# A change to a kernel

A Trainium2 kernel in Tile for eight cores. Each change is traced through the code before it is run; then its result is given, and at the end why.

## The inputs

From the reference program:

~~~python
D_MODEL = 1024
BATCH = 1
SEQ = 256
DEPTH = 2
D_PLE = 256
D_POOL = 512
D_CONV = D_MODEL - D_POOL
POOL_WINDOWS = (2, 4, 8, 16)
N_POOL_GROUPS = len(POOL_WINDOWS)
POOL_GROUP_DIM = D_POOL // N_POOL_GROUPS
CONV_WIDTH = 31
D_IN_PROJ = D_POOL + 2 * D_CONV
D_FF_DENSE = 2816
N_EXPERTS = 8
TOP_K = 2
D_FF_EXPERT = 3584
N_DENSE = (DEPTH + 1) // 2
N_MOE = DEPTH // 2
DEEPNORM_ALPHA = (2.0 * DEPTH) ** 0.25
DEEPNORM_BETA = (8.0 * DEPTH) ** -0.25
LN_EPS = 1e-5
kernel_name = "hybrid_pool_conformer_moe_deepnorm"
_drawn_inputs = setup_float32
def setup_float32(seed: int = 0) -> dict:
    key = jax.random.key(0)
    ks = iter(jax.random.split(key, 32))
    f32 = jnp.float32
    def nrm(shape, scale):
        return jax.random.normal(next(ks), shape, f32) * scale
    def gain(shape):
        return 1.0 + nrm(shape, 0.02)
    L = DEPTH
    return {
        "x": nrm((BATCH, SEQ, D_MODEL), 1.0),
        "p": nrm((DEPTH, BATCH, SEQ, D_PLE), 1.0),
        "w_in": nrm((L, D_MODEL, D_IN_PROJ), D_MODEL ** -0.5),
        "pool_w": nrm((L, N_POOL_GROUPS, POOL_GROUP_DIM, POOL_GROUP_DIM), POOL_GROUP_DIM ** -0.5),
        "pool_scale": gain((L, D_POOL)),
        "conv_w": nrm((L, CONV_WIDTH, D_CONV), CONV_WIDTH ** -0.5),
        "conv_b": nrm((L, D_CONV), 0.02),
        "conv_ln_g": gain((L, D_CONV)),
        "conv_ln_b": nrm((L, D_CONV), 0.02),
        "conv_pw": nrm((L, D_CONV, D_CONV), D_CONV ** -0.5),
        "w_out": nrm((L, D_MODEL, D_MODEL), DEEPNORM_BETA * D_MODEL ** -0.5),
        "ln1_g": gain((L, D_MODEL)),
        "ln1_b": nrm((L, D_MODEL), 0.02),
        "dense_w1": nrm((N_DENSE, D_MODEL, D_FF_DENSE), D_MODEL ** -0.5),
        "dense_w3": nrm((N_DENSE, D_MODEL, D_FF_DENSE), D_MODEL ** -0.5),
        "dense_w2": nrm((N_DENSE, D_FF_DENSE, D_MODEL), DEEPNORM_BETA * D_FF_DENSE ** -0.5),
        "router_w": nrm((N_MOE, D_MODEL, N_EXPERTS), D_MODEL ** -0.5),
        "exp_w1": nrm((N_MOE, N_EXPERTS, D_MODEL, D_FF_EXPERT), D_MODEL ** -0.5),
        "exp_w3": nrm((N_MOE, N_EXPERTS, D_MODEL, D_FF_EXPERT), D_MODEL ** -0.5),
        "exp_w2": nrm((N_MOE, N_EXPERTS, D_FF_EXPERT, D_MODEL), DEEPNORM_BETA * D_FF_EXPERT ** -0.5),
        "ln2_g": gain((L, D_MODEL)),
        "ln2_b": nrm((L, D_MODEL), 0.02),
        "ple_gate_w": nrm((L, D_MODEL, D_MODEL), D_MODEL ** -0.5),
        "ple_w": nrm((L, D_PLE, D_MODEL), DEEPNORM_BETA * D_PLE ** -0.5),
    }
def setup_float32(seed=0):
    import zlib
    import numpy as np
    out = dict(_drawn_inputs(seed))
    spreads = {}
    factors = {'pool_scale': 7.327, 'conv_b': 5.899, 'conv_ln_g': 7.109, 'conv_ln_b': 8.0}
    for name, (base, spread) in spreads.items():
        noise = np.random.default_rng([zlib.crc32(name.encode()), seed]).standard_normal(out[name].shape)
        drawn = base * np.exp(spread * noise) if base else spread * noise
        out[name] = __import__('jax').numpy.asarray(drawn.astype(out[name].dtype))
    for name, factor in factors.items():
        out[name] = (out[name] * factor).astype(out[name].dtype)
    return out
def setup_inputs():
    return {k: jnp.asarray(v).astype(jnp.bfloat16) for k, v in setup_float32(0).items()}
~~~

## The kernel

This version passes the check below. Lines that stand in the diff are not repeated here, as marked.

~~~python
import numpy as np
import ml_dtypes
from concourse import mybir
import concourse.bass as bass
ACT = mybir.ActivationFunctionType
OP = mybir.AluOpType
BF = mybir.dt.bfloat16
F32 = mybir.dt.float32
F32R = mybir.dt.float32r
AX = mybir.AxisListType
ALPHA = 4.0 ** 0.25
EPS = 1e-5
G = [list(range(8))]
def input_shard_spec():
    c = ("core_a", "core_b", "hbm")
    return {
        "pool_w": (None, ("core_a", "core_b"), None, "hbm"),
        "pool_scale": (None, c),
        "conv_w": (None, None, c),
        "conv_b": (None, c),
        "dense_w1": (None, None, c),
        "dense_w3": (None, None, c),
        "dense_w2": (None, c, None),
        "exp_w1": (None, c, None, None),
        "exp_w3": (None, c, None, None),
        "exp_w2": (None, c, None, None),
    }
def _consts():
    bf = ml_dtypes.bfloat16
    ident = np.eye(128, dtype=np.float32)
    band = np.zeros((4, 128, 2, 256), np.float32)
    for g, w in enumerate((2, 4, 8, 16)):
        m = np.zeros((256, 256), np.float32)
        for t in range(256):
            lo = max(0, t - w + 1)
            m[lo : t + 1, t] = 1.0 / min(t + 1, w)
            m[t, t] -= 1.0
        band[g] = m.reshape(2, 128, 256).transpose(1, 0, 2)
    tri = np.triu(np.ones((128, 128), np.float32), 1)
    iota = np.broadcast_to(np.arange(256, dtype=np.float32), (128, 256))
    misc = np.concatenate([ident, tri, iota], axis=1).astype(bf)
    return misc, band.astype(bf)
def kernel(tc, ins, outs):
    nc = tc.nc
    misc_np, band_np = _consts()
    misc_d = nc.inline_tensor(misc_np, name="c_misc")
    band_d = nc.inline_tensor(band_np, name="c_band")
# ... lines 48 to 53 stand in the diff
        d = nc.sync.dma_start(out=out, in_=in_)
        chain.append(d)
        return d
    def wload(out, in_):
# ... lines 58 to 63 stand in the diff
    with ExitStack() as es:
        cp = es.enter_context(tc.sbuf_pool(name="const", bufs=1))
        wp = es.enter_context(tc.sbuf_pool(name="wts", bufs=1))
        ap = es.enter_context(tc.sbuf_pool(name="act", bufs=1))
        a2 = es.enter_context(tc.sbuf_pool(name="act2", bufs=2))
        xp = es.enter_context(tc.sbuf_pool(name="xch", bufs=4))
# ... lines 70 to 79 stand in the diff
        tri = misc[:, 128:256]
        iota = misc[:, 256:512]
        win, winp = [None] * 2, [None] * 2
        def load_win(i, f):
            w = wp.tile([128, 8, 128], BF, name="win_vg", tag="win_vg")
            src = ins["w_in"][i].rearrange("(k p) c -> p k c", p=128)
            f(w[:, :, 0:64], src[:, :, bass.ds(pid * 64 + 512, 64)])
            f(w[:, :, 64:128], src[:, :, bass.ds(pid * 64 + 1024, 64)])
            wpl = wp.tile([128, 8, 128], BF, name="win_p", tag="win_p")
# ... lines 89 to 116 stand in the diff
            wload(t[:], ins["pool_w"][i, 0])
            plw[i] = t
            t = wp.tile([128, 8, 1024], BF, name="WM", tag="WM")
            wload(t[64:128, :, 0:512], ins["conv_pw"][i].rearrange("(r p) c -> p r c", p=64))
            srcw = ins["w_out"][i, 0:512].rearrange("(r p) c -> p r c", p=64)
            for h in range(2):
                wload(t[0:64, 4 * h : 4 * h + 4], srcw[:, 4 * h : 4 * h + 4])
            WM[i] = t
            t = wp.tile([128, 4, 1024], BF, name="WC", tag="WC")
            srcw = ins["w_out"][i, 512:1024].rearrange("(k p) c -> p k c", p=128)
            for h in range(2):
                wload(t[:, 2 * h : 2 * h + 2], srcw[:, 2 * h : 2 * h + 2])
            WC[i] = t
        load_mix(0)
        DN = wp.tile([128, 8704], BF, name="DN", tag="DN")
        dw1 = DN[:, 0:2816].rearrange("p (k c) -> p k c", k=8)
        dw3 = DN[:, 2816:5632].rearrange("p (k c) -> p k c", k=8)
        dw2 = DN[:, 5632:8704].rearrange("p (k c) -> p k c", k=3)
        wload(dw1, ins["dense_w1"][0].rearrange("(k p) c -> p k c", p=128))
        wload(dw3, ins["dense_w3"][0].rearrange("(k p) c -> p k c", p=128))
        wload(dw2[:, 0:2, :], ins["dense_w2"][0, 0:256].rearrange("(k p) c -> p k c", p=128))
        wload(dw2[0:96, 2, :], ins["dense_w2"][0, 256:352])
        def load_ple(i, tg, tp):
            g = wp.tile([128, 8, 1024], BF, name="gw", tag=tg)
            gsrc = ins["ple_gate_w"][i].rearrange("(k p) c -> p k c", p=128)
            for q in range(4):
                wload(g[:, 2 * q : 2 * q + 2], gsrc[:, 2 * q : 2 * q + 2])
            w = wp.tile([128, 2, 1024], BF, name="pw", tag=tp)
            wload(w[:], ins["ple_w"][i].rearrange("(k p) c -> p k c", p=128))
            return g, w
        ones512 = cp.tile([128, 128], BF, name="ones512")
        nc.vector.memset(ones512[:], 1.0 / 512)
        ones1024 = cp.tile([128, 128], BF, name="ones1024")
        nc.vector.memset(ones1024[:], 1.0 / 1024)
# ... lines 151 to 206 stand in the diff
                inc = cc.remote_dma_broadcast_einops(out, in_, remote_sem=recv, **kw)
                cc.wait_inc(recv, inc, acquire=[out])
        def coll_tok(out, in_):
            with tc.collective(replica_groups=G, shared_outs=[out], sems=1) as cc:
                (recv,) = cc.sems
                inc = 0
                for b in range(2):
                    inc += cc.remote_dma_broadcast_einops(
                        out[:, b], in_[16 * b : 16 * b + 16], remote_sem=recv, repeat="R j f -> S (R j) f"
                    )
                cc.wait_inc(recv, inc, acquire=[out])
        def own_tokens(X, dst):
            v = X[:].rearrange("p k (b r j) -> p k b r j", b=2, r=8)
            dv = dst[:].rearrange("p k (b j) -> p k b j", b=2)
            for b in range(2):
                nc.vector.tensor_copy(dv[:, :, b, :], v[:, :, b, bass.ds(pidv, 1), :].rearrange("p k o j -> p k (o j)"))
        def ln_tail(sl, z, T, g, b, out, tag):
# ... lines 224 to 248 stand in the diff
            nc.gpsimd.memset(V2[:, 0:30], 0.0)
            nc.gpsimd.memset(V2[64:128, 284:288], 0.0)
# ... lines 251 to 282 stand in the diff
            for r in range(8):
                nc.tensor.matmul(T[:, 1, :], ones512[64:128], sq[64:128, r, :], start=False, stop=(r == 7), skip_group_check=True)
            pm = pp.tile([128, 8, 32], F32, name="pm", tag="mm")
            for m in range(8):
                for r in range(8):
                    nc.tensor.matmul(
                        pm[:, m, :], WM[i][0:64, r, m * 128 : (m + 1) * 128], YA[0:64, r, :],
                        start=(m == 0 and r == 0), stop=False, skip_group_check=True,
                    )
            sn = ap.tile([128, 8, 32], F32, name="sn", tag="sn")
# ... lines 293 to 298 stand in the diff
                    nc.tensor.matmul(
                        pc[:, m, :], WM[i][64:128, r, m * 128 : (m + 1) * 128], s[64:128, r, :],
                        start=(m == 0 and r == 0), stop=(m == 3 and r == 7), skip_group_check=True,
                    )
            yv = ap.tile([128, 4, 32], BF, name="yv", tag="yv")
            nc.vector.tensor_copy(yv[:], pc[:])
            for m in range(8):
                for k in range(4):
                    nc.tensor.matmul(
                        pm[:, m, :], WC[i][:, k, m * 128 : (m + 1) * 128], yv[:, k, :],
                        start=False, stop=(m == 7 and k == 3), skip_group_check=True,
                    )
            return resid_ln(xo[:], pm[:], 0, i)
        def resid_ln(xf, pm, jn, i):
            z = ap.tile([128, 8, 32], F32, name="z", tag="z")
            nc.vector.scalar_tensor_tensor(z[:], xf, ALPHA, pm, OP.mult, OP.add)
            sq = ap.tile([128, 8, 32], BF, name="sq", tag="sq")
            nc.scalar.activation(sq[:], z[:], ACT.Square)
            zb = ap.tile([128, 8, 32], BF, name="zb", tag="zb")
            nc.vector.tensor_copy(zb[:], z[:])
            T = pp.tile([128, 2, 32], F32, name="T", tag="mm")
            for r in range(8):
                nc.tensor.matmul(T[:, 0, :], ones1024[:], zb[:, r, :], start=(r == 0), stop=False, skip_group_check=True)
            for r in range(8):
                nc.tensor.matmul(T[:, 1, :], ones1024[:], sq[:, r, :], start=False, stop=(r == 7), skip_group_check=True)
            xo = a2.tile([128, 8, 32], F32, name="xn", tag="xn")
            c0 = jn * 32 + i * 8
            ln_tail(slice(0, 128), z[:], T[:], VA[:, c0 : c0 + 8], VA[:, c0 + 16 : c0 + 24], xo[:], "r")
            xb = a2.tile([128, 8, 32], BF, name="xb", tag="xb")
            nc.scalar.copy(xb[:], xo[:])
# ... lines 329 to 334 stand in the diff
                nc.tensor.matmul(ps[:], ident, rc[:, r, :], start=(r == 0), stop=(r == 7))
# ... lines 336 to 342 stand in the diff
        coll(X1[:].rearrange("p r k t -> p r (k t)"), x1b[:].rearrange("p k t -> p (k t)"), repeat="R p f -> S p R f")
        h = ap.tile([128, 3, 256], BF, name="h", tag="hd")
        for m in range(3):
            mm = 128 if m < 2 else 96
            h13 = pp.tile([128, 2, 256], F32, name="h13", tag="mm")
            for j, w in enumerate((dw1, dw3)):
                for k in range(8):
                    nc.tensor.matmul(
                        h13[0:mm, j, :].rearrange("p (r t) -> p r t", r=8), w[:, k, m * 128 : m * 128 + mm], X1[:, :, k, :],
                        start=(k == 0), stop=(k == 7),
                    )
            sl = a2.tile([128, 256], F32, name="sl", tag="sl")
            nc.scalar.activation(sl[0:mm], h13[0:mm, 0, :], ACT.Silu)
            nc.vector.tensor_mul(h[0:mm, m, :], sl[0:mm], h13[0:mm, 1, :])
        def evac_pf(pf, pa, c2):
            o = pf[:].rearrange("p s (m t) -> p m s t", m=8)[:, 2 * c2 : 2 * c2 + 2]
            src = pa[:].rearrange("p j (s t) -> p j s t", s=8)
            if c2 % 2 == 0:
                nc.vector.tensor_copy(o, src)
            else:
                nc.scalar.copy(o, src)
        pf = xp.tile([128, 8, 256], BF, name="pf", tag="X")
        for c2 in range(4):
            pa = pp.tile([128, 2, 256], F32, name="pa", tag="mm")
            for j in range(2):
                c = c2 * 2 + j
                for m in range(3):
                    mm = 128 if m < 2 else 96
                    nc.tensor.matmul(pa[:, j, :], dw2[0:mm, m, c * 128 : (c + 1) * 128], h[0:mm, m, :], start=(m == 0), stop=(m == 2))
            evac_pf(pf, pa, c2)
        ew = []
        NB = 8
        def load_exp(c):
            a = ep.tile([128, 8, 256], BF, name="ew1", tag="ew1")
            b = ep.tile([128, 8, 256], BF, name="ew3", tag="ew3")
            e2 = ep.tile([128, 2, 1024], BF, name="ew2", tag="ew2")
            for t, n in ((a, "exp_w1"), (b, "exp_w3")):
                wload(t[:], ins[n][0, 0, :, c * 256 : (c + 1) * 256].rearrange("(k p) f -> p k f", p=128))
            wload(e2[:], ins["exp_w2"][0, 0, c * 256 : (c + 1) * 256, :].rearrange("(k p) f -> p k f", p=128))
            ew.append((a, b, e2))
        for c in range(4):
            load_exp(c)
        def ple(i, x2, x2b, gw, pw, out):
            pTo = ap.tile([128, 2, 32], BF, name="pTo", tag="pTo")
            own_tokens(pT[i], pTo)
            pq = pp.tile([128, 8, 32], F32, name="pq1", tag="mm")
            for m in range(8):
                for k in range(2):
                    nc.tensor.matmul(
                        pq[:, m, :], pw[:, k, m * 128 : (m + 1) * 128], pTo[:, k, :],
                        start=(m == 0 and k == 0), stop=(m == 7 and k == 1), skip_group_check=True,
                    )
            pg = pp.tile([128, 8, 32], F32, name="pg1", tag="mm")
            for m in range(8):
                for k in range(8):
                    nc.tensor.matmul(
                        pg[:, m, :], gw[:, k, m * 128 : (m + 1) * 128], x2b[:, k, :],
                        start=(m == 0 and k == 0), stop=(m == 7 and k == 7), skip_group_check=True,
                    )
            tg = ap.tile([128, 8, 32], F32, name="tg1", tag="tg")
            nc.scalar.activation(tg[:], pg[:], ACT.Tanh, scale=0.5)
            t2 = ap.tile([128, 8, 32], F32, name="t21", tag="t2")
            nc.vector.scalar_tensor_tensor(t2[:], tg[:], 1.0, pq[:], OP.add, OP.mult)
            nc.vector.tensor_add(out, x2[:], t2[:])
            return t2
        ps = reduce_scatter(pf)
        x2, x2b = resid_ln(x1[:], ps, 1, 0)
        x3b = ap.tile([128, 8, 32], BF, name="x3b", tag="x3b")
        t2 = ple(0, x2, x2b, gw0, pw0, x3b[:])
        x3 = ap.tile([128, 8, 32], F32, name="x3", tag="xo")
        nc.vector.tensor_add(x3[:], x2[:], t2[:])
        X3 = xp.tile([128, 8, 8, 32], BF, name="X3", tag="X")
        coll(X3[:].rearrange("p r k t -> p r (k t)"), x3b[:].rearrange("p k t -> p (k t)"), repeat="R p f -> S p R f")
        load_mix(1)
        for c in range(4, 6):
            load_exp(c)
# ... lines 419 to 430 stand in the diff
        pty = pp.tile([32, 8, 128], BF, name="pty", tag="mm")
# ... lines 432 to 441 stand in the diff
        i8 = ap.tile([32, 8], mybir.dt.uint32, name="i8", tag="i8")
        nc.vector.max(m8[:], L[:])
        nc.vector.max_index(i8[:], m8[:], L[:])
        i8f = ap.tile([32, 8], F32, name="i8f", tag="i8f")
        nc.vector.tensor_copy(i8f[:], i8[:])
        dm = ap.tile([32, 1], F32, name="dm", tag="dm")
        nc.vector.tensor_sub(dm[:], m8[:, 0:1], m8[:, 1:2])
        th = ap.tile([32, 1], F32, name="th", tag="th")
        nc.scalar.activation(th[:], dm[:], ACT.Tanh, scale=0.5)
        w12 = ap.tile([32, 2], F32, name="w12", tag="w12")
        nc.vector.tensor_scalar(w12[:, 0:1], th[:], 0.5, 0.5, OP.mult, OP.add)
        nc.vector.tensor_scalar(w12[:, 1:2], th[:], -0.5, 0.5, OP.mult, OP.add)
        ga = ap.tile([32, 8], F32, name="ga", tag="ga")
        gb = ap.tile([32, 8], F32, name="gb", tag="gb")
        nc.vector.tensor_scalar(ga[:], iota[0:32, 0:8], i8f[:, 0:1], w12[:, 0:1], OP.is_equal, OP.mult)
# ... lines 457 to 463 stand in the diff
        nc.vector.tensor_scalar(mk[:], gate[:], 0.0, None, OP.is_gt)
        mkb = ap.tile([128, 2], BF, name="mkb", tag="mkb")
        nc.vector.tensor_copy(mkb[:], mk[:])
        pr = pp.tile([128, 4], F32, name="pr", tag="mm")
        nc.tensor.matmul(pr[:, 2:3], onesb[:], mkb[:, 0:1], start=True, stop=False, skip_group_check=True)
        nc.tensor.matmul(pr[:, 2:3], onesb[:], mkb[:, 1:2], start=False, stop=False, skip_group_check=True)
# ... lines 470 to 513 stand in the diff
            h13 = hps[f % 3]
# ... lines 515 to 523 stand in the diff
        def down(f, hh):
            e2 = ew[f // 2][2]
            ff = f % 2
            for q in range(2):
                nc.tensor.matmul(
                    po[:, 0, q * 512 : (q + 1) * 512], hh[:, 0:128], e2[:, ff, q * 512 : (q + 1) * 512],
                    start=(f == 0), stop=(f == NF - 1), skip_group_check=True,
# ... lines 531 to 537 stand in the diff
        for f in range(NF):
            hh = up(f)
            if prev is not None:
                down(f - 1, prev)
                if f % 2 == 0 and (f - 1) // 2 + NB < 14:
                    load_exp((f - 1) // 2 + NB)
            prev = hh
        down(NF - 1, prev)
        ptS = pp.tile([128, 2, 256], BF, name="ptS", tag="mm")
        for jb in range(2):
            for b in range(2):
                nc.tensor.transpose(ptS[:, jb, b * 128 : (b + 1) * 128], Pg[:, b, jb * 128 : (jb + 1) * 128], ident)
        Sm = ap.tile([128, 2, 256], BF, name="Sm", tag="Sm")
        for jb in range(2):
            nc.scalar.copy(
                Sm[:, jb].rearrange("p (s b j) -> p b s j", s=8, b=2), ptS[:, jb].rearrange("p (b s j) -> p b s j", s=8, b=2)
            )
        O = xp.tile([128, 2, 1024], BF, name="O", tag="X")
        for jb in range(2):
            nc.vector.tensor_copy(O[:, jb, 0:512], po[:, jb, 0:512])
            nc.scalar.copy(O[:, jb, 512:1024], po[:, jb, 512:1024])
        pf = xp.tile([128, 8, 256], BF, name="pf2", tag="X")
        for c2 in range(4):
            pa = pp.tile([128, 2, 256], F32, name="pa2", tag="mm")
            for j in range(2):
                c = c2 * 2 + j
                for jb in range(2):
                    nc.tensor.matmul(pa[:, j, :], O[:, jb, c * 128 : (c + 1) * 128], Sm[:, jb, :], start=(jb == 0), stop=(jb == 1))
            evac_pf(pf, pa, c2)
        ps = reduce_scatter(pf)
        y2, y2b = resid_ln(y1[:], ps, 1, 1)
        y3b = ap.tile([128, 8, 32], BF, name="y3b", tag="x3b")
        ple(1, y2, y2b, gw1, pw1, y3b[:])
        pt = pp.tile([32, 8, 128], BF, name="ptf", tag="mm")
        for k in range(8):
            nc.tensor.transpose(pt[:, k, :], y3b[:, k, :], ident)
        ot = ap.tile([32, 8, 128], BF, name="ot", tag="yt")
        nc.scalar.copy(ot[:, 0:4], pt[:, 0:4])
        nc.vector.tensor_copy(ot[:, 4:8], pt[:, 4:8])
        OUT = xp.tile([128, 2, 1024], BF, name="OUT", tag="X")
        coll_tok(OUT[:], ot[:].rearrange("p k c -> p (k c)"))
        ov = outs[0][0].rearrange("(b p) c -> p b c", p=128)
        nc.sync.dma_start(out=ov[:, 0, :], in_=OUT[:, 0])
        nc.scalar.dma_start(out=ov[:, 1, :], in_=OUT[:, 1])
~~~

## The check

Each version is built for the chip and then run in the instruction-level simulator with its race detector on. The run must end, and the outputs must be finite and agree with the reference within bounds. A version can fail by a data race, a semaphore race, a deadlock, NaN or inf, wrong values, a read of memory that it has not written, or a refusal by the build. The simulator fills memory that was never written with NaN and refuses most reads of bytes that still belong to an earlier tile. Tile gives a tile its slot at its first write; tiles of one tag take their slots in the order in which the code first writes them, while other ready work may be reordered; a deadlock over slots is found when the kernel is built. The race detector takes semaphore waits and drains, with what follows from them, as order. Queue order serves between TensorE's matmuls and transposes, except in the row-tile case below; on another engine it does not order a compute instruction's write after an earlier compute instruction's read, whatever the distance. It also counts as data races, when nothing orders them, two engines on one PSUM bank and 32-partition quadrant, reads included; two matmuls from different row tiles of one tiling mode into one bank and quadrant; and two Pool instructions in which different Q7 cores both read or both write the same 16 partitions, the cores being counted from each operand's start partition. A wait on an engine's compute instruction covers its earlier compute instructions. Most reads of SBUF or PSUM bytes last written under another tensor's name are refused, padding included.

## Change 1, to the kernel above

~~~diff
--- before.py
+++ after.py
@@ -48,6 +48,7 @@
     pid = nc.sync.partition_id()
     pidv = nc.vector.partition_id()
     chain = []
+    gates = []
     DEPTH = 3
     SY = mybir.DependencyInfo(mybir.DependencyClass.Sync, mybir.DependencyReason.DATA)
     def load(out, in_):
@@ -58,6 +59,8 @@
         d = nc.sync.dma_start(out=out, in_=in_)
         if len(chain) >= DEPTH:
             tc.add_manual_dep(d.ins, chain[-DEPTH].ins.name, SY, reason="pace")
+        while gates:
+            tc.add_manual_dep(d.ins, gates.pop().ins.name, SY, reason="gate")
         chain.append(d)
         return d
     from contextlib import ExitStack
@@ -70,10 +73,11 @@
         ep = es.enter_context(tc.sbuf_pool(name="exp", bufs=8))
         pp = es.enter_context(tc.psum_pool(name="ps", bufs=4))
         acc_p = es.enter_context(tc.psum_pool(name="psacc", bufs=1))
+        nc.scalar.preload_act_table(ACT.Silu)
         x_nat = xp.tile([128, 2, 1024], BF, name="x_nat", tag="X")
         xv = ins["x"][0].rearrange("(b p) c -> p b c", p=128)
         misc = cp.tile([128, 512], BF, name="misc")
-        load(misc[:], misc_d[:, :])
+        nc.scalar.dma_start(out=misc[:], in_=misc_d[:, :])
         for b in range(2):
             load(x_nat[:, b, :], xv[:, b, :])
         ident = misc[:, 0:128]
@@ -89,28 +93,23 @@
             f(wpl[:], src[:, :, bass.ds((pid // 2) * 128, 128)])
             win[i], winp[i] = w, wpl
         load_win(0, load)
-        cw = cp.tile([16, 2, 128], BF, name="cw")
-        nc.vector.memset(cw[:], 0.0)
-        for i in range(2):
-            fl = ins["conv_w"][i].flatten()
-            nc.scalar.dma_start(out=cw[0:15, i, :], in_=fl[0 : 15 * 128].rearrange("(k f) -> k f", k=15))
-            nc.scalar.dma_start(out=cw[15:16, i, 0:64], in_=fl[15 * 128 : 31 * 64].unsqueeze(0))
+        cw = cp.tile([31, 2, 64], BF, name="cw")
+        nc.scalar.dma_start(out=cw[:], in_=ins["conv_w"].rearrange("i k c -> k i c"))
+        band = cp.tile([128, 2, 256], BF, name="band")
+        load(band[:], band_d[bass.ds(pid // 2, 1), :, :, :].rearrange("o p b t -> p (o b) t"))
         vecB = cp.tile([36, 128], BF, name="vecB")
-        nc.vector.memset(vecB[:], 0.0)
-        nc.scalar.dma_start(out=vecB[32:34, 0:64], in_=ins["conv_b"][:, :])
-        nc.scalar.dma_start(out=vecB[34:36, 0:64], in_=ins["pool_scale"][:, :])
+        nc.gpsimd.memset(vecB[:], 0.0)
+        nc.gpsimd.dma_start(out=vecB[32:34, 0:64], in_=ins["conv_b"][:, :])
+        nc.gpsimd.dma_start(out=vecB[34:36, 0:64], in_=ins["pool_scale"][:, :])
         for j, n in enumerate(("conv_ln_g", "conv_ln_b")):
-            nc.scalar.dma_start(out=vecB[16 * j : 16 * j + 16, 64:128], in_=ins[n].rearrange("i (r c) -> (i r) c", c=64))
+            nc.gpsimd.dma_start(out=vecB[16 * j : 16 * j + 16, 64:128], in_=ins[n].rearrange("i (r c) -> (i r) c", c=64))
         vecA = cp.tile([64, 128], BF, name="vecA")
         for j, n in enumerate(("ln1_g", "ln1_b", "ln2_g", "ln2_b")):
-            nc.scalar.dma_start(out=vecA[16 * j : 16 * j + 16, :], in_=ins[n].rearrange("i (k c) -> (i k) c", c=128))
+            nc.gpsimd.dma_start(out=vecA[16 * j : 16 * j + 16, :], in_=ins[n].rearrange("i (k c) -> (i k) c", c=128))
         p_nat = cp.tile([128, 2, 2, 256], BF, name="p_nat")
-        for i in range(2):
-            nc.scalar.dma_start(out=p_nat[:, i], in_=ins["p"][i, 0].rearrange("(b t) c -> t b c", t=128))
+        nc.gpsimd.dma_start(out=p_nat[:], in_=ins["p"][:, 0].rearrange("i (b t) c -> t i b c", t=128))
         rw8 = cp.tile([8, 128, 8], BF, name="rw8")
-        nc.scalar.dma_start(out=rw8[:], in_=ins["router_w"][0].rearrange("(k p) e -> k p e", p=128))
-        band = cp.tile([128, 2, 256], BF, name="band")
-        load(band[:], band_d[bass.ds(pid // 2, 1), :, :, :].rearrange("o p b t -> p (o b) t"))
+        nc.gpsimd.dma_start(out=rw8[:], in_=ins["router_w"][0].rearrange("(k p) e -> k p e", p=128))
         plw, WM, WC = [None] * 2, [None] * 2, [None] * 2
         def load_mix(i):
             t = wp.tile([128, 64], BF, name="plw", tag="plw")
@@ -151,56 +150,68 @@
         onesb = cp.tile([128, 128], BF, name="onesb")
         nc.vector.memset(onesb[:], 1.0)
         po = acc_p.tile([128, 2, 1024], F32, name="po")
-        nc.vector.memset(po[:, 1, :], 0.0)
+        sls = []
+        for q in range(3):
+            t = cp.tile([128, 256], F32, name=f"esl{q}")
+            nc.gpsimd.memset(t[:], 0.0)
+            sls.append(t)
+        I2 = cp.tile([128, 64], BF, name="I2")
+        nc.vector.tensor_add(I2[:], ident[:, 0:64], ident[:, 64:128])
+        wT = cp.tile([128, 2, 16], BF, name="wT")
+        nc.vector.memset(wT[:], 0.0)
+        D = []
+        def build_D(i, eng):
+            d = cp.tile([128, 16, 64], BF, name=f"D{i}")
+            eng.tensor_tensor(
+                d[:],
+                I2[:].unsqueeze(1).to_broadcast([128, 16, 64]),
+                wT[:, i, :].unsqueeze(2).to_broadcast([128, 16, 64]),
+                OP.mult,
+            )
+            D.append(d)
         X = xp.tile([128, 8, 256], BF, name="X0", tag="X")
         for q in range(4):
             pt = pp.tile([128, 2, 256], BF, name="pt", tag="mm")
-            for k2 in range(2):
-                for b in range(2):
+            for b in range(2):
+                for k2 in range(2):
                     k = q * 2 + k2
                     nc.tensor.transpose(pt[:, k2, b * 128 : (b + 1) * 128], x_nat[:, b, k * 128 : (k + 1) * 128], ident)
             if q % 2 == 0:
                 nc.vector.tensor_copy(X[:, 2 * q : 2 * q + 2, :], pt[:])
             else:
                 nc.scalar.copy(X[:, 2 * q : 2 * q + 2, :], pt[:])
-        pt = pp.tile([128, 64], BF, name="ptv", tag="mm")
-        nc.tensor.transpose(pt[:], vecA[:], ident[0:64, 0:64])
+        pt = pp.tile([64, 2, 32], BF, name="ptc", tag="mm")
+        for i in range(2):
+            nc.tensor.transpose(pt[:, i, 0:31], cw[:, i, :], ident[0:31, 0:31])
+        nc.scalar.mul(wT[0:64, :, :], pt[:].rearrange("p i (k o) -> p i k o", o=2)[:, :, :, 0], 0.5)
+        nc.scalar.mul(wT[64:128, :, 0:15], pt[:, :, 0:30].rearrange("p i (k o) -> p i k o", o=2)[:, :, :, 1], 0.5)
+        build_D(0, nc.vector)
         VA = cp.tile([128, 64], F32, name="VA")
-        nc.vector.tensor_copy(VA[:], pt[:])
-        pt = pp.tile([128, 36], BF, name="ptv", tag="mm")
-        nc.tensor.transpose(pt[:], vecB[:], ident[0:36, 0:36])
         VB = cp.tile([128, 36], F32, name="VB")
-        nc.vector.tensor_copy(VB[:], pt[:])
-        I2 = cp.tile([128, 64], BF, name="I2")
-        nc.vector.tensor_add(I2[:], ident[:, 0:64], ident[:, 64:128])
-        D = []
-        for i in range(2):
-            pt = pp.tile([128, 16], BF, name="ptc", tag="mm")
-            nc.tensor.transpose(pt[:], cw[:, i, :], ident[0:16, 0:16])
-            wT = cp.tile([128, 16], BF, name=f"wT{i}")
-            nc.scalar.mul(wT[:], pt[:], 0.5)
-            d = cp.tile([128, 16, 64], BF, name=f"D{i}")
-            nc.vector.tensor_tensor(
-                d[:],
-                I2[:].unsqueeze(1).to_broadcast([128, 16, 64]),
-                wT[:].unsqueeze(2).to_broadcast([128, 16, 64]),
-                OP.mult,
-            )
-            D.append(d)
         pT = []
-        for i in range(2):
-            pt = pp.tile([128, 2, 256], BF, name="ptp", tag="mm")
-            for k in range(2):
-                for b in range(2):
-                    nc.tensor.transpose(pt[:, k, b * 128 : (b + 1) * 128], p_nat[:, i, b, k * 128 : (k + 1) * 128], ident)
-            t = cp.tile([128, 2, 256], BF, name=f"pT{i}")
-            nc.scalar.mul(t[:], pt[:], 0.5)
-            pT.append(t)
-        pt = pp.tile([128, 8, 8], BF, name="ptr", tag="mm")
-        for e in range(8):
-            nc.tensor.transpose(pt[:, e, :], rw8[:, :, e], ident[0:8, 0:8])
         rwf = cp.tile([128, 8, 8], F32, name="rwf")
-        nc.vector.tensor_copy(rwf[:].rearrange("p k e -> p e k"), pt[:])
+        def params_b():
+            pt = pp.tile([128, 36], BF, name="ptv", tag="mm")
+            nc.tensor.transpose(pt[:], vecB[:], ident[0:36, 0:36])
+            nc.vector.tensor_copy(VB[:], pt[:])
+        def params():
+            pt = pp.tile([128, 64], BF, name="ptv", tag="mm")
+            nc.tensor.transpose(pt[:], vecA[:], ident[0:64, 0:64])
+            nc.vector.tensor_copy(VA[:], pt[:])
+            for i in range(2):
+                pt = pp.tile([128, 2, 256], BF, name="ptp", tag="mm")
+                for k in range(2):
+                    for b in range(2):
+                        nc.tensor.transpose(pt[:, k, b * 128 : (b + 1) * 128], p_nat[:, i, b, k * 128 : (k + 1) * 128], ident)
+                t = cp.tile([128, 2, 256], BF, name=f"pT{i}")
+                nc.scalar.mul(t[:], pt[:], 0.5)
+                pT.append(t)
+            pt = pp.tile([128, 8, 8], BF, name="ptr", tag="mm")
+            for e in range(8):
+                nc.tensor.transpose(pt[:, e, :], rw8[:, :, e], ident[0:8, 0:8])
+            nc.vector.tensor_copy(rwf[:].rearrange("p k e -> p e k"), pt[:])
+            build_D(1, nc.gpsimd)
+            nc.vector.memset(po[:, 1, :], 0.0)
         def coll(out, in_, **kw):
             with tc.collective(replica_groups=G, shared_outs=[out], sems=1) as cc:
                 (recv,) = cc.sems
@@ -224,25 +235,26 @@
             n_ = sl.stop - sl.start
             bt = lambda a: a.unsqueeze(1).to_broadcast([n_, 8, 32])
             bc = lambda a: a.unsqueeze(2).to_broadcast([n_, 8, 32])
-            mq = ap.tile([128, 2, 32], F32, name="mq", tag="mq")[sl]
-            nc.vector.tensor_copy(mq, T)
+            mm = ap.tile([128, 32], F32, name="mm", tag="mm")[sl]
+            nc.vector.tensor_copy(mm, T[:, 0, :])
             ve = ap.tile([128, 32], F32, name="ve", tag="ve")[sl]
-            nc.vector.tensor_mul(ve, mq[:, 0, :], mq[:, 0, :])
-            nc.vector.scalar_tensor_tensor(ve, mq[:, 1, :], EPS, ve, OP.add, OP.subtract)
+            nc.vector.tensor_mul(ve, mm, mm)
+            nc.vector.scalar_tensor_tensor(ve, T[:, 1, :], EPS, ve, OP.add, OP.subtract)
             nc.vector.tensor_scalar(ve, ve, EPS, None, OP.max)
             sd = ap.tile([128, 32], F32, name="sd", tag="sd")[sl]
             nc.scalar.activation(sd, ve, ACT.Sqrt)
+            nc.scalar.preload_act_table(ACT.Silu)
             nz = ap.tile([128, 8, 32], F32, name="nz", tag="nz")[sl]
-            nc.vector.tensor_sub(nz, z, bt(mq[:, 0, :]))
-            nc.vector.tensor_mul(nz, nz, bc(g))
+            nc.vector.tensor_sub(nz, z, bt(mm))
             rs = ap.tile([128, 32], F32, name="rs", tag="rs")[sl]
             nc.vector.reciprocal(rs, sd)
+            nc.vector.tensor_mul(nz, nz, bc(g))
             nc.vector.tensor_mul(nz, nz, bt(rs))
             nc.vector.tensor_add(out, nz, bc(b))
-        def mixer(i, X, xo):
+        def mixer(i, xk, n4, xo, post, post2):
             pvg = pp.tile([128, 256], F32, name="pvg", tag="mm")
             for k in range(8):
-                nc.tensor.matmul(pvg[:], win[i][:, k, :], X[:, k, :], start=(k == 0), stop=(k == 7))
+                nc.tensor.matmul(n4(pvg[:]), win[i][:, k, :], xk(k), start=(k == 0), stop=(k == 7))
             sg = ap.tile([64, 256], F32, name="sg", tag="sg")
             nc.scalar.activation(sg[:], pvg[64:128, :], ACT.Tanh, scale=0.5)
             V2 = ap.tile([128, 288], BF, name="V2", tag="V2")
@@ -251,32 +263,35 @@
             nc.gpsimd.memset(V2[0:64, 284:288], 0.0)
             nc.vector.scalar_tensor_tensor(V2[0:64, 30:286], sg[:], 1.0, pvg[0:64, :], OP.add, OP.mult)
             nc.vector.tensor_copy(V2[64:128, 29:285], V2[0:64, 30:286])
-            pu = pp.tile([128, 2, 128], F32, name="pu", tag="mm")
-            for b in range(2):
-                for k in range(8):
-                    nc.tensor.matmul(pu[:, b, :], X[:, k, b * 128 : (b + 1) * 128], winp[i][:, k, :], start=(k == 0), stop=(k == 7))
-            u = ap.tile([128, 2, 128], BF, name="u", tag="u")
+            pu = pp.tile([128, 256], F32, name="pu", tag="mm")
+            for k in range(8):
+                nc.tensor.matmul(n4(pu[:]), winp[i][:, k, :], xk(k), start=(k == 0), stop=(k == 7))
+            u = ap.tile([128, 256], BF, name="u", tag="u")
             nc.scalar.copy(u[:], pu[:])
             py = pp.tile([64, 256], F32, name="py", tag="mm")
             for k in range(16):
                 nc.tensor.matmul(py[:], D[i][:, k, :], V2[:, 2 * k : 2 * k + 256], start=(k == 0), stop=(k == 15))
-            pd = pp.tile([128, 256], F32, name="pd", tag="mm")
+            pd = pp.tile([128, 2, 64], F32, name="pd", tag="mm")
             for b in range(2):
-                nc.tensor.matmul(pd[:], u[:, b, :], band[:, b, :], start=(b == 0), stop=(b == 1))
-            d = ap.tile([128, 256], BF, name="d", tag="d")
+                nc.tensor.matmul(pd[:, b, :], u[:, b * 128 : (b + 1) * 128], plw[i][:], start=(b == 0), stop=(b == 1), skip_group_check=True)
+            d = ap.tile([128, 2, 64], BF, name="d", tag="d")
             nc.vector.tensor_copy(d[:], pd[:])
             ym = ap.tile([128, 8, 32], BF, name="ym", tag="ym")
+            post()
+            nc.scalar.preload_act_table(ACT.Sqrt)
             perm = lambda a: a.rearrange("p s (b j) -> p b s j", b=2)
             nat = lambda a: a.rearrange("p (b s j) -> p b s j", b=2, s=8)
             nc.scalar.activation(perm(ym[64:128]), nat(py[:]), ACT.Identity, bias=VB[0:64, 32 + i : 33 + i])
             ppo = pp.tile([64, 256], F32, name="ppo", tag="mm")
-            nc.tensor.matmul(ppo[:], plw[i][:], d[:], start=True, stop=True)
+            for b in range(2):
+                nc.tensor.matmul(ppo[:], d[:, b, :], band[:, b, :], start=(b == 0), stop=(b == 1))
             nc.vector.tensor_scalar(perm(ym[0:64]), nat(ppo[:]), VB[0:64, 34 + i : 35 + i], None, OP.mult)
             YA = a2.tile([128, 8, 32], BF, name="YA", tag="YA")
             coll(YA[:], ym[:], rearrange="R p S t -> S p R t")
+            post2()
             yc = YA[64:128]
             sq = ap.tile([128, 8, 32], BF, name="sqc", tag="sq")
-            nc.scalar.activation(sq[64:128], yc, ACT.Square)
+            gates.append(nc.scalar.activation(sq[64:128], yc, ACT.Square))
             T = pp.tile([128, 2, 32], F32, name="Tc", tag="mm")
             for r in range(8):
                 nc.tensor.matmul(T[:, 0, :], ones512[64:128], YA[64:128, r, :], start=(r == 0), stop=False, skip_group_check=True)
@@ -293,6 +308,7 @@
             ln_tail(slice(64, 128), yc, T[64:128], VB[64:128, i * 8 : i * 8 + 8], VB[64:128, 16 + i * 8 : 24 + i * 8], sn[64:128], "c")
             s = ap.tile([128, 8, 32], BF, name="s", tag="s")
             nc.scalar.activation(s[64:128], sn[64:128], ACT.Silu)
+            nc.scalar.preload_act_table(ACT.Sqrt)
             pc = pp.tile([128, 4, 32], F32, name="pc", tag="mm")
             for m in range(4):
                 for r in range(8):
@@ -329,6 +345,7 @@
             return xo, xb
         def reduce_scatter(pf_bf):
             rc = xp.tile([128, 8, 256], BF, name="rc", tag="X")
+            nc.scalar.preload_act_table(ACT.Sqrt)
             coll(rc[:], pf_bf[:], rearrange="R p S t -> S p R t")
             ps = pp.tile([128, 256], F32, name="rs_ps", tag="mm")
             for r in range(8):
@@ -336,7 +353,7 @@
             return ps[:].rearrange("p (m t) -> p m t", m=8)
         xf0 = ap.tile([128, 8, 32], F32, name="xo", tag="xo")
         own_tokens(X, xf0)
-        x1, x1b = mixer(0, X, xf0)
+        x1, x1b = mixer(0, lambda k: X[:, k, :], lambda a: a, xf0, params_b, params)
         gw0, pw0 = load_ple(0, "WM", "WC")
         load_win(1, wload)
         X1 = xp.tile([128, 8, 8, 32], BF, name="X1", tag="X")
@@ -419,12 +436,9 @@
         gw1, pw1 = load_ple(1, "DN", "pw1")
         for c in range(6, NB):
             load_exp(c)
-        X3n = xp.tile([128, 8, 256], BF, name="X3n", tag="X")
         X3v = X3[:].rearrange("p r k (b j) -> p k b r j", b=2)
-        X3w = X3n[:].rearrange("p k (b r j) -> p k b r j", b=2, r=8)
-        for q in range(8):
-            (nc.vector.tensor_copy, nc.scalar.copy, nc.gpsimd.tensor_copy)[q % 2](X3w[:, q], X3v[:, q])
-        y1, y1b = mixer(1, X3n, x3)
+        n4 = lambda a: a.rearrange("p (b r j) -> p b r j", b=2, r=8)
+        y1, y1b = mixer(1, lambda k: X3v[:, k], n4, x3, lambda: None, lambda: None)
         pl = pp.tile([32, 8], F32, name="pl", tag="mm")
         for k in range(8):
             nc.tensor.matmul(pl[:], y1[:, k, :], rwf[:, k, :], start=(k == 0), stop=(k == 7))
@@ -432,10 +446,8 @@
         for k in range(8):
             nc.tensor.transpose(pty[:, k, :], y1b[:, k, :], ident)
         yt = ap.tile([32, 8, 128], BF, name="yt", tag="yt")
-        nc.scalar.copy(yt[:, 0:4], pty[:, 0:4])
-        nc.vector.tensor_copy(yt[:, 4:8], pty[:, 4:8])
-        XT = xp.tile([128, 2, 1024], BF, name="XT", tag="X")
-        coll_tok(XT[:], yt[:].rearrange("p k c -> p (k c)"))
+        nc.scalar.copy(yt[:, 0:5], pty[:, 0:5])
+        nc.vector.tensor_copy(yt[:, 5:8], pty[:, 5:8])
         L = ap.tile([32, 8], F32, name="L", tag="L")
         nc.vector.tensor_copy(L[:], pl[:])
         m8 = ap.tile([32, 8], F32, name="m8", tag="m8")
@@ -457,7 +469,22 @@
         nc.vector.tensor_scalar(gb[:], iota[0:32, 0:8], i8f[:, 1:2], w12[:, 1:2], OP.is_equal, OP.mult)
         nc.vector.tensor_add(ga[:], ga[:], gb[:])
         GA = ap.tile([128, 2, 8], F32, name="GA", tag="GA")
-        coll_tok(GA[:], ga[:])
+        XT = xp.tile([128, 2, 1024], BF, name="XT", tag="X")
+        ytf = yt[:].rearrange("p k c -> p (k c)")
+        with tc.collective(replica_groups=G, shared_outs=[XT[:], GA[:]], sems=2) as cc:
+            sx, sg = cc.sems
+            ix = ig = 0
+            for b in range(2):
+                ix += cc.remote_dma_broadcast_einops(XT[:, b], ytf[16 * b : 16 * b + 16], remote_sem=sx, repeat="R j f -> S (R j) f")
+            for b in range(2):
+                ig += cc.remote_dma_broadcast_einops(GA[:, b], ga[16 * b : 16 * b + 16], remote_sem=sg, repeat="R j f -> S (R j) f")
+            cc.wait_inc(sg, ig, acquire=[GA[:]])
+            cc.wait_inc(sx, ix, acquire=[XT[:]])
+        hps = []
+        for q in range(3):
+            t = pp.tile([128, 2, 256], F32, name="eh13", tag="mm")
+            nc.vector.memset(t[:], 0.0)
+            hps.append(t)
         gate = ap.tile([128, 2], F32, name="gate", tag="gate")
         nc.vector.tensor_copy(gate[:], GA[:, :, bass.ds(pidv, 1)].rearrange("p b o -> p (b o)"))
         mk = ap.tile([128, 2], F32, name="mk", tag="mk")
@@ -470,44 +497,47 @@
         nc.tensor.matmul(pr[:, 0:1], tri, mkb[:, 0:1], start=False, stop=False, skip_group_check=True)
         nc.tensor.matmul(pr[:, 1:2], onesb[:], mkb[:, 0:1], start=False, stop=False, skip_group_check=True)
         nc.tensor.matmul(pr[:, 1:2], tri, mkb[:, 1:2], start=False, stop=True, skip_group_check=True)
-        rk = ap.tile([128, 2], F32, name="rk", tag="rk")
-        nc.vector.scalar_tensor_tensor(rk[:], pr[:, 0:2], 1.0, mk[:], OP.add, OP.mult)
-        nc.vector.tensor_scalar(rk[:], rk[:], -1.0, None, OP.add)
         cnt = ap.tile([1, 2], mybir.dt.int32, name="cnt", tag="cnt")
         cf = ap.tile([1, 2], F32, name="cf", tag="cf")
         nc.vector.tensor_scalar(cf[:, 0:1], pr[0:1, 2:3], 1.0, None, OP.max)
         nc.vector.tensor_scalar(cf[:, 1:2], pr[0:1, 2:3], 128.0, 511.0, OP.is_gt, OP.mult)
         nc.vector.tensor_scalar(cf[:, 1:2], cf[:, 1:2], 1.0, None, OP.add)
         nc.vector.tensor_copy(cnt[:], cf[:])
-        rn = nc.tensor.value_load(cnt[0:1, 0:1], min_val=1, max_val=256)
-        rb = nc.tensor.value_load(cnt[0:1, 1:2], min_val=1, max_val=512)
-        sr_n = nc.tensor.shape_register(0)
-        sr_b = nc.tensor.shape_register(1)
-        nc.tensor.move_shape([sr_n, sr_b], [[(1, rn)], [(1, rb)]])
+        rk = ap.tile([128, 2], F32, name="rk", tag="rk")
+        nc.vector.scalar_tensor_tensor(rk[:], pr[:, 0:2], 1.0, mk[:], OP.add, OP.mult)
+        nc.vector.tensor_scalar(rk[:], rk[:], -1.0, None, OP.add)
+        dyn = {}
+        for en, eng in (("pe", nc.tensor), ("act", nc.scalar), ("dve", nc.vector)):
+            rn = eng.value_load(cnt[0:1, 0:1], min_val=1, max_val=256)
+            if en == "pe":
+                rb = eng.value_load(cnt[0:1, 1:2], min_val=1, max_val=512)
+                regs = [eng.shape_register(0), eng.shape_register(1)]
+                eng.move_shape(regs, [[(1, rn)], [(1, rb)]])
+            else:
+                regs = [eng.shape_register(0), eng.shape_register(1)]
+                eng.move_shape(regs, [[(1, rn)], [(1, rn), (256, 2)]])
+            dyn[en] = regs
+        dy = lambda a, en, j=0: a.shape_from_register(dyn[en][j])
         P = ap.tile([128, 2, 256], BF, name="P", tag="P")
         Pg = ap.tile([128, 2, 256], BF, name="Pg", tag="Pg")
         for b in range(2):
             nc.vector.tensor_scalar(P[:, b, :], iota, rk[:, b : b + 1], None, OP.is_equal)
         for b in range(2):
-            nc.vector.tensor_scalar(Pg[:, b, :], iota, rk[:, b : b + 1], gate[:, b : b + 1], OP.is_equal, OP.mult)
+            nc.gpsimd.tensor_scalar(Pg[:, b, :], iota, rk[:, b : b + 1], gate[:, b : b + 1], OP.is_equal, OP.mult)
         XG = xp.tile([128, 8, 256], BF, name="XG", tag="X")
         for kp in range(4):
-            pa = pp.tile([128, 2, 256], F32, name="pxg", tag="mm")
+            if kp < 2:
+                pa = po[:, 0, kp * 512 : (kp + 1) * 512].rearrange("p (j t) -> p j t", j=2)
+            else:
+                pa = pp.tile([128, 2, 256], F32, name="pxg", tag="mm")[:]
             for j in range(2):
                 k = kp * 2 + j
                 for b in range(2):
-                    nc.tensor.matmul(pa[:, j, :], XT[:, b, k * 128 : (k + 1) * 128], P[:, b, :], start=(b == 0), stop=(b == 1))
+                    nc.tensor.matmul(dy(pa[:, j, :], "pe"), XT[:, b, k * 128 : (k + 1) * 128], dy(P[:, b, :], "pe"), start=(b == 0), stop=(b == 1))
             if kp % 2 == 0:
-                nc.vector.tensor_copy(XG[:, 2 * kp : 2 * kp + 2, :], pa[:])
+                nc.vector.tensor_copy(dy(XG[:, 2 * kp : 2 * kp + 2, :], "dve", 1), dy(pa, "dve", 1))
             else:
-                nc.scalar.copy(XG[:, 2 * kp : 2 * kp + 2, :], pa[:])
-        hps = []
-        for q in range(3):
-            t = pp.tile([128, 2, 256], F32, name="eh13", tag="mm")
-            nc.vector.memset(t[:], 0.0)
-            hps.append(t)
-        dyn = lambda a: a.shape_from_register(sr_n)
-        dyb = lambda a: a.shape_from_register(sr_b)
+                nc.scalar.activation(dy(XG[:, 2 * kp : 2 * kp + 2, :], "act", 1), dy(pa, "act", 1), ACT.Copy)
         NF = 28
         def up(f):
             a, b3, _ = ew[f // 2]
@@ -515,9 +545,9 @@
             ff = f % 2
             for j, w in enumerate((a, b3)):
                 for k in range(8):
-                    nc.tensor.matmul(dyn(h13[:, j, :]), w[:, k, ff * 128 : (ff + 1) * 128], dyn(XG[:, k, :]), start=(k == 0), stop=(k == 7))
-            sl = a2.tile([128, 256], F32, name="esl", tag="sl")
-            nc.scalar.activation(sl[:], h13[:, 0, :], ACT.Silu)
+                    nc.tensor.matmul(dy(h13[:, j, :], "pe"), w[:, k, ff * 128 : (ff + 1) * 128], dy(XG[:, k, :], "pe"), start=(k == 0), stop=(k == 7))
+            sl = sls[f % 3]
+            nc.scalar.activation(dy(sl[:], "act"), dy(h13[:, 0, :], "act"), ACT.Silu)
             hh = a2.tile([128, 256], BF, name="ehh", tag="ehh")
             nc.vector.tensor_mul(hh[:], sl[:], h13[:, 1, :])
             return hh
@@ -531,7 +561,7 @@
                 )
             for q in range(2):
                 nc.tensor.matmul(
-                    dyb(po[:, 1, q * 512 : (q + 1) * 512]), hh[:, 128:256], dyb(e2[:, ff, q * 512 : (q + 1) * 512]),
+                    dy(po[:, 1, q * 512 : (q + 1) * 512], "pe", 1), hh[:, 128:256], dy(e2[:, ff, q * 512 : (q + 1) * 512], "pe", 1),
                     start=(f == 0), stop=(f == NF - 1), skip_group_check=True,
                 )
         prev = None
~~~

### Trace

1. The hunks, in order.
 - `gates` list; `wload` adds dependencies on gated instructions.
 - `preload_act_table` calls; `misc` load moves to the ACT queue.
 - `cw` becomes [31,2,64]; `band` loads earlier; `vecB`, `vecA`, `p_nat`, `rw8` load from the Pool queue.
 - New `esl0..2` and `wT` [128,2,16]; `ptc` is [64,2,32]; `params_b`/`params` defer VB, VA, pT, rwf, D1 and the `po[:, 1]` memset.
 - `ln_tail` copies only T[:,0] to `mm`.
 - `mixer` takes `xk`, `n4`; projects before pooling.
 - X3n disappears; XT and GA share one collective with two semaphores.
 - `hps` move ahead of `pr`; ACT and DVE get shape registers; Pg moves to Pool; XG and Silu become dynamic; `po[:, 0]` serves kp 0 and 1.

2. Gates. Can the new dependency close a cycle? `gates.append(nc.scalar.activation(sq[64:128], yc, ACT.Square))` runs in mixer 0; the next `wload` is in `load_ple(0, "WM", "WC")`, written after that mixer. Mixer 1's gate is popped by the first `load_exp` inside the expert loop (c = 8). The Square needs YA, whose inputs were loaded earlier. Every edge points backward in the code, so no cycle.

3. Conv weights. `cw` [31,2,64] is filled wholly by one DMA of the (2,31,64) shard. Transpose i writes `pt[:, i, 0:31]`: elements 0..30 and 32..62 of 64. The count is odd; the Trainium skill's PSUM page says a 2-byte transpose then zeroes the half-word after the last element. Those are elements 31 and 63, in the tile's padding. Does anything read them? The first mul takes o=0 of 16 pairs: 0,2,…,30. The second takes o=1 of `0:30`: 1,3,…,29. Neither touches 31. The first covers `wT[0:64]`, the second `wT[64:128, :, 0:15]`, and column 15 there stays 0 from `nc.vector.memset(wT[:], 0.0)`. The old layout had taps 2k and 2k+1 in the two halves, tap 30 last; it is the same.

4. Deferred parameters. VB is first read by the Identity activation's bias; `post()` precedes it and is `params_b` for mixer 0. VA is first read in `resid_ln`, after `post2()`. `pT[0]` is indexed in `ple`, `D[1]` in mixer 1, `rwf` at `pl`: all after `params`. `vecB` is memset whole on Pool, then four DMAs overwrite parts, so its transpose reads no unwritten byte; `vecA` gets 4×16 rows, all 64. `p_nat` is filled by one DMA over t,i,b,c with matching 128,2,2,256.

5. "mm" slots in mixer 0, four of them: pvg, pu, py, pd, then ptv takes pvg's, ppo takes pu's. pvg frees after sg and the V2 write; pu after `u`. py waits for VB, which waits for ptv, which waits for pvg's slot and comes after pd's first write. The next tiles (ptv, ptp, ptp, ptr) need py, pd, the first ptv and ppo, each with readers that precede. No cycle over slots.

6. Pool branch algebra. `pu` is now channels × 256 tokens. `pd[:, b, :]` = u block (128 channels × 128 tokens) transposed times plw [128,64], giving tokens × 64. Only b=0 has start; b=1 writes other columns of the same bank whose bits that start cleared, so it overwrites. Then `ppo` sums over b `d[:, b, :]` against `band[:, b, :]`, 64 × 256. Projection and pooling commute, so the values match up to rounding at similar magnitude.

7. Mixer 1's operand. `X3v[:, k]` has dims p,b,r,j = 128,2,8,16; `n4` gives the output 2,8,16 with token = b·128+r·16+j. Both `pvg` and `pu` come out in natural order as X3n gave. Three free dims fit the 4-D operand.

8. `ln_tail`: `ve` = T1+EPS−mm², one PSUM input per instruction; `mm` is sliced by `sl`, so partitions agree. Unchanged result.

9. Collective. XT's two broadcasts count into `sx`, GA's into `sg`; each wait uses its own sum, `ix` or `ig`, and acquires its own output. Could one stream satisfy the other's wait? No, the semaphores are distinct. XT's X slot comes from a tile released by earlier readers; `yt` and `ga` are written before.

10. Slots of "mm" around the experts: pl, pty, three eh13, pr, pxg, pxg, ptS. eh13 hold three slots until the last `up`. pr takes the fourth and frees after `rk` and `cf`; the kp=2 pxg takes it, its DVE copy frees it for kp=3, then ptS. `value_load` needs only cnt. No tile waits on a later one.

11. `po[:, 0]` for kp 0 and 1: each slice is 512 fp32, one bank. Each j group starts and stops before the next, so a clear loses nothing. Bank kp 0 is read by DVE, kp 1 by ACT; `down(0)` later writes with start=True over all 512 columns, after XG is complete because `hh` depends on it. `po[:, 1]` is two other banks, zeroed in `params`.

12. Dynamic widths. Say rn = 64. XG copies use `[(1, rn), (256, 2)]`; both `pa` and XG have j-step 256 elements, so either nesting order names the same 2×64 pairs. XG columns 64.. stay unwritten; every reader is `dy(XG[:, k, :], "pe")`, width 64. PSUM columns read equal those written. Does anything read past rn? `tensor_mul(hh[:], sl[:], h13[:, 1, :])` reads 256 of each: h13 has its memset, and `sls` has the Pool memset. f=0,1,2 take sl 0,1,2; f=3 rewrites sl0's same 64 columns after f=0's mul, a tracked write-after-read; f=27 takes sl0. Columns beyond stay 0, so hh is 0 there. Minimum rn=1 comes from the max with 1.0.

13. Pool work: `build_D(1, nc.gpsimd)` and Pg read and write SBUF only. Do they clash over Q7 cores? All new Pool operands start at partition 0, so a given core meets the same partitions. The retained `V2[64:128, 284:288]` memset counts from 64, as before the change. Pg's inputs iota, rk, gate are all written by then.

14. SBUF bytes per partition: wp 50304, ep 98304, xp 16384, ap about 19168, act2 7168, const 17888 with esl's 3072. Sum 209216 against about 208 KiB, so about 3776 remain on that limit.

15. PSUM reads of pty by ACT (0:5) and DVE (5:8) share a bank; Tile serializes same-bank pairs of two engines within a tensor, so the shifted split changes nothing.

16. Weighing. No fault was established. What stays open is builder acceptance of `preload_act_table`, shape registers on ACT and DVE, and Pool's `tensor_scalar` compare; the printed lines show nothing against them. The riskiest new access is the partly written XG and `sl`; it closes by `dy(XG[:, k, :], "pe")` and `nc.gpsimd.memset(t[:], 0.0)`. The forecast is a pass.

Verdict before the run: it passes the check (chance of passing: 77 in 100).

### Result

The version passed the check.

## Why change 1 passed

A near version read memory that it had not written, or went out of bounds:

~~~text
concourse.bass_interp.WorkerFailure: Worker process crashed during simulation: 1 (exit code 1), 2 (exit code 1), 3 (exit code 1), 4 (exit code 1), 5 (exit code 1), 6 (exit code 1), 7 (exit code 1), 8 (exit code 1)
Worker 1 raised RuntimeError: Attempt to read data for sbuf tensor VA_215 (id: 30) accessed memory that's uninitialized
(The other workers' errors are in this exception's `raised`, and on stderr.)
~~~

From that version to this one:

~~~diff
--- before.py
+++ after.py
@@ -252,5 +252,5 @@
             nc.vector.tensor_mul(nz, nz, bt(rs))
             nc.vector.tensor_add(out, nz, bc(b))
-        def mixer(i, xk, n4, xo, post):
+        def mixer(i, xk, n4, xo, post, post2):
             pvg = pp.tile([128, 256], F32, name="pvg", tag="mm")
             for k in range(8):
@@ -289,4 +289,5 @@
             YA = a2.tile([128, 8, 32], BF, name="YA", tag="YA")
             coll(YA[:], ym[:], rearrange="R p S t -> S p R t")
+            post2()
             yc = YA[64:128]
             sq = ap.tile([128, 8, 32], BF, name="sqc", tag="sq")
@@ -353,6 +354,5 @@
         xf0 = ap.tile([128, 8, 32], F32, name="xo", tag="xo")
         own_tokens(X, xf0)
-        x1, x1b = mixer(0, lambda k: X[:, k, :], lambda a: a, xf0, params_b)
-        params()
+        x1, x1b = mixer(0, lambda k: X[:, k, :], lambda a: a, xf0, params_b, params)
         gw0, pw0 = load_ple(0, "WM", "WC")
         load_win(1, wload)
@@ -439,5 +439,5 @@
         X3v = X3[:].rearrange("p r k (b j) -> p k b r j", b=2)
         n4 = lambda a: a.rearrange("p (b r j) -> p b r j", b=2, r=8)
-        y1, y1b = mixer(1, lambda k: X3v[:, k], n4, x3, lambda: None)
+        y1, y1b = mixer(1, lambda k: X3v[:, k], n4, x3, lambda: None, lambda: None)
         pl = pp.tile([32, 8], F32, name="pl", tag="mm")
         for k in range(8):
~~~

The near version broke at the late fill of `VA`. The change declares `VA` early but moves its only write, `nc.vector.tensor_copy(VA[:], pt[:])`, into `params()`.

Its first read lies inside `mixer(0, ...)` itself: the mixer ends with `return resid_ln(xo[:], pm[:], 0, i)`, and `resid_ln` passes `VA[:, c0 : c0 + 8]` and `VA[:, c0 + 16 : c0 + 24]` to `ln_tail`. The write must therefore be emitted before that return. `post2()`, placed after `coll(YA[:], ym[:], rearrange="R p S t -> S p R t")`, does this for mixer 0, where it is `params`.

The near version called `params()` on the line after `mixer(0, ...)`, so the reads of `VA` came first in the code. Tile orders accesses as the code states them and cannot make a read wait for a write emitted later. The message names `VA_215` as uninitialized, which fits; the reading instruction is not named, but the code reads `VA` only through the `ln_tail` call in `resid_ln`, and mixer 0's is the one that comes before `params()` there.

`VB` was safe in both versions through `params_b` in `post()`, ahead of the `Identity` bias. `pT`, `rwf`, `D[1]` and the `po[:, 1]` memset have their first uses after mixer 0. The rule that bytes must be written before a read comes from the check and the message.

On a chip. No chip run of this version is shown, and a pass in the simulator leaves that open.

The trace in hindsight. The forecast was right. Step 4 decided it: it places the first read of `VA` in `resid_ln`, after `post2()`, which is the exact line the near version lacked. Step 16 then named XG and `sl` as riskiest, a different access, though step 12 closes that one soundly.

Step 14 is false: "const 17888" and "Sum 209216", leaving "3776". At the 32-byte rounding its other totals use, const is 17760, the sum is 209088 and about 3,700 bytes remain.

The pass settles step 16's open doubts for the build and simulator: `preload_act_table`, shape registers on ACT and DVE, and the Pool `tensor_scalar` were accepted.

To carry over. When a parameter fill is deferred into a callback, find the first read of each buffer it fills, including reads inside a function's return call, and check that the callback runs before it.
